# A change to a kernel

A Trainium2 kernel in Tile. Each change is traced through the code before it is run; then its result is given, and at the end why.

## The inputs

From the reference program:

~~~python
D_MODEL = 2048
BATCH = 1
SEQ = 256
DEPTH = 1
PLE_DIM = 256
ATTN_HEADS = 8
ATTN_HEAD_DIM = 128
ATTN_BLOCK = 128
MLSTM_HEADS = 4
MLSTM_QK_DIM = 128
MLSTM_V_DIM = 256
MLSTM_CHUNK = 64
CONV_WIDTH = 4
ATTN_WIDTH = ATTN_HEADS * ATTN_HEAD_DIM
MLSTM_QK_WIDTH = MLSTM_HEADS * MLSTM_QK_DIM
MLSTM_WIDTH = MLSTM_HEADS * MLSTM_V_DIM
MIX_WIDTH = ATTN_WIDTH + MLSTM_WIDTH
D_FF = -(-8 * D_MODEL // (3 * 256)) * 256
IN_WIDTHS = (ATTN_WIDTH, ATTN_WIDTH, ATTN_WIDTH, ATTN_HEADS,
             MLSTM_QK_WIDTH, MLSTM_QK_WIDTH, MLSTM_WIDTH, MLSTM_HEADS, MLSTM_HEADS, MLSTM_WIDTH)
IN_COLS = sum(IN_WIDTHS)
EPS = 1e-6
kernel_name = 'fox_mlstm_parallel_hybrid_block'
_first_inputs = setup_inputs
_narrow_inputs = setup_inputs
~~~

The reference program's inputs, by name, type and shape:

~~~text
x: float32 [1, 256, 2048]
p: float32 [1, 1, 256, 256]
w_norm_mix: float32 [1, 2048]
w_in: float32 [1, 2048, 6160]
fox_f_bias: float32 [1, 8]
q_norm_w: float32 [1, 128]
k_norm_w: float32 [1, 128]
mlstm_conv_w: float32 [1, 4, 1024]
mlstm_conv_b: float32 [1, 1024]
mlstm_i_bias: float32 [1, 4]
mlstm_f_bias: float32 [1, 4]
mlstm_out_norm_w: float32 [1, 1024]
w_out: float32 [1, 2048, 2048]
w_norm_ffn: float32 [1, 2048]
w_ffn_gate: float32 [1, 2048, 5632]
w_ffn_up: float32 [1, 2048, 5632]
w_ffn_down: float32 [1, 5632, 2048]
w_norm_ple: float32 [1, 2048]
w_ple_gate: float32 [1, 2048, 2048]
w_ple_proj: float32 [1, 256, 2048]
w_ple_post_norm: float32 [1, 2048]
~~~

## The kernel

This version passes the check below. Parts that the changes do not touch are left out, as marked.

~~~python
from contextlib import ExitStack, contextmanager
import concourse.bass as bass
import concourse.tile as tile
from concourse import mybir
from concourse.masks import make_identity
F32 = mybir.dt.float32
F32R = mybir.dt.float32r
BF16 = mybir.dt.bfloat16
I32 = mybir.dt.int32
AF = mybir.ActivationFunctionType
ALU = mybir.AluOpType
AX = mybir.AxisListType
P = 128
EPS = 1e-6
NEG = -1e30
def block_kernel(ctx, tc, x, p, w_norm_mix, w_in, fox_f_bias, q_norm_w, k_norm_w, conv_w, conv_b,
                 i_bias, f_bias, out_norm_w, w_out, w_norm_ffn, w_gate, w_up, w_down, w_norm_ple,
                 w_ple_gate, w_ple_proj, w_ple_post, out):
    nc = tc.nc
    x, p, out = x[0], p[0, 0], out[0]
    w_in, w_out, w_gate, w_up, w_down = w_in[0], w_out[0], w_gate[0], w_up[0], w_down[0]
    w_ple_gate, w_ple_proj = w_ple_gate[0], w_ple_proj[0]
    D = x.shape[1]
    DFF = w_gate.shape[1]
    KD = D // P
    const = ctx.enter_context(tc.tile_pool(name="const", bufs=1))
    res = ctx.enter_context(tc.tile_pool(name="res", bufs=1))
    act = ctx.enter_context(tc.tile_pool(name="act", bufs=8))
    wpool = ctx.enter_context(tc.tile_pool(name="wpool", bufs=4))
    quads = ctx.enter_context(tc.tile_pool(name="quads", bufs=1))
    small = ctx.enter_context(tc.tile_pool(name="small", bufs=2))
    dram = ctx.enter_context(tc.tile_pool(name="dram", bufs=2, space=bass.MemoryType.DRAM))
    ps = ctx.enter_context(tc.tile_pool(name="ps", bufs=2, space=bass.MemoryType.PSUM))
    ident = const.tile([P, P], F32, name="ident")
    make_identity(nc, ident)
    zeros = quads.tile([P, 1024], BF16, name="tq")[:, 0:512]
    nc.vector.memset(zeros, 0.0)
    busy = ps.tile([P, 512], F32, name="sc")
    def keep_busy(n):
        for _ in range(n):
            nc.tensor.matmul(busy, zeros[:, 0:P], zeros, start=True, stop=True)
    keep_busy(6)
    xres = res.tile([P, 2, D], F32, name="xres")
    x_v = x.rearrange("(b p) k -> p b k", p=P)
    rows_a = const.tile([16, P], F32, name="rows_a")
    def load_x(c0, c1):
        nc.sync.dma_start(out=xres[:, :, c0:c1], in_=x_v[:, :, c0:c1])
    rows_b = const.tile([82, P], F32, name="rows_b")
    def load_rows_b():
        r0 = 0
        for src in (w_norm_ffn[0], w_norm_ple[0], out_norm_w[0], conv_w[0].rearrange("t c -> (t c)"), conv_b[0],
                    q_norm_w[0], k_norm_w[0]):
            nr = src.shape[0] // P
            nc.sync.dma_start(out=rows_b[r0:r0 + nr, :], in_=src.rearrange("(a c) -> a c", c=P))
            r0 += nr
        for c0, src in ((0, fox_f_bias[0]), (8, f_bias[0]), (12, i_bias[0])):
            nc.sync.dma_start(out=gb[:, c0:c0 + src.shape[0]], in_=src.partition_broadcast(P))
    gb = const.tile([P, 16], F32, name="gb")
    vec_a = const.tile([P, 16], F32, name="vec_a")
    vec_b = const.tile([P, 82], F32, name="vec_b")
    def load_vec(rows, vec, n):
        t = ps.tile([P, 512], F32, name="tr")
        nc.tensor.transpose(t[:, 0:n], rows, ident[0:n, 0:n])
        nc.vector.tensor_copy(vec, t[:, 0:n])
    v_ffn, v_ple, v_on, v_cw, v_cb = 0, 16, 32, 40, 72
    v_q, v_k = 80, 81
    @contextmanager
    def in_order(engines):
        traced = nc.cur_bb.bb.instructions
        start = len(traced)
        yield
        last = {}
        for ins in list(traced[start:]):
            if ins.engine in engines:
                if ins.engine in last:
                    tc.add_manual_dep(ins, last[ins.engine].name,
                                      mybir.DependencyInfo(mybir.DependencyClass.NoSync, mybir.DependencyReason.DATA),
                                      reason="in_order")
                last[ins.engine] = ins
    def rsqrt(y, ss, scale, shape):
        v = small.tile(shape, F32, name="rs_v")
        t = small.tile(shape, F32, name="rs_t")
        nc.vector.tensor_scalar(v, ss, scale, EPS, ALU.mult, ALU.add)
        nc.vector.tensor_scalar(t.bitcast(I32), v.bitcast(I32), 1, None, ALU.logical_shift_right)
        nc.vector.tensor_scalar(y.bitcast(I32), t.bitcast(I32), -1, 0x5f3759df, ALU.mult, ALU.add)
        for _ in range(3):
            nc.vector.tensor_tensor(t, y, y, op=ALU.mult)
            nc.vector.scalar_tensor_tensor(t, v, -0.5, t, op0=ALU.mult, op1=ALU.mult)
            nc.vector.scalar_tensor_tensor(y, t, 1.5, y, op0=ALU.add, op1=ALU.mult)
    def sumsq(dst, src):
        sq = small.tile([P, 512], BF16, name="sq")
        n = src.shape[-1]
        nc.scalar.activation(sq[:, 0:n], src, AF.Square, accum_out=dst)
    def new_act():
        return (act.tile([P, 4, 256], F32R, name="act_h"), act.tile([P, 4, 256], F32R, name="act_l"))
    def split(dst, k, nk, src, scales=None):
        def part(a, k, nk):
            v = a[:, k:k + nk, :]
            return v if len(src.shape) == 3 else v.rearrange("p k (t r) -> p k t r", r=32)
        if scales is None:
            hi, lo = part(dst[0], k, nk), part(dst[1], k, nk)
            nc.scalar.copy(hi, src)
            nc.vector.tensor_tensor(lo, src, hi.bitcast(F32), op=ALU.subtract)
            return
        for j in range(nk):
            nc.scalar.activation(part(dst[0], k + j, 1), src[:, j:j + 1], AF.Copy, scale=scales[j])
        for j in range(nk):
            nc.vector.scalar_tensor_tensor(part(dst[1], k + j, 1), src[:, j:j + 1], scales[j],
                                           part(dst[0], k + j, 1).bitcast(F32), op0=ALU.mult, op1=ALU.subtract)
    bg = []
    class Task:
        def __init__(self, steps, after=()):
            self.steps, self.after, self.done = steps, after, False
            bg.append(self)
        def step(self):
            said = next(self.steps, bg)
            if said is bg:
                self.done = True
                bg.remove(self)
            return said
    def advance(count):
        for t in [t for t in bg if all(a.done for a in t.after)]:
            if count and t.step() is not held:
                count -= 1
    made_by = {}
    def transpose_pair(srcs):
        t = ps.tile([P, 2, 256], F32, name="tr")
        for j in range(2):
            for b in range(2):
                nc.tensor.transpose(t[:, j, b * P:(b + 1) * P], srcs(b, j), ident)
        return t
    def transpose_in(dst, srcs, k0, n, scales=None):
        for j0 in range(0, n, 2):
            if j0:
                yield
            t = transpose_pair(lambda b, j: srcs(b, j0 + j))
            split(dst, k0 + j0, 2, t, scales and scales[j0:j0 + 2])
    held = []
    def transposed(srcs, gap=2):
        while held:
            yield held
        held.append(srcs)
        t = quads.tile([P, 2, 4, 4, 32], F32, name="tq")
        for b in range(2):
            nc.vector.transpose(t[:, b], srcs(b).rearrange("p (k j c) -> p j k c", k=4, j=4))
        yield
        d = dram.tile([4, 32, 2, 4, P], F32, name="swap")
# ... lines 148 to 150 left out
        for _ in range(gap):
            yield
        q = quads.tile([P, 8, 4, 32], F32, name="quad")
        nc.gpsimd.dma_start(out=q.rearrange("p t k r -> p (t k r)"), in_=d.rearrange("j c b i e -> (j c) (b i e)"))
        for _ in range(gap):
            yield
        return q.rearrange("p t k r -> p k t r")
    def split_by_blocks(dst, srcs, scales=None, gap=2):
        tv = yield from transposed(srcs, gap)
        for k in range(0, 4, 2):
            split(dst, k, 2, tv[:, k:k + 2], scales and scales[k:k + 2])
            if not k:
                yield
        held.pop()
    def load_piece(w, kt, nk, c0, n):
        wr = wpool.tile([P, 1024], F32, name="wr")[:, 0:nk * n].rearrange("p (k n) -> p k n", k=nk)
        nc.sync.dma_start(out=wr, in_=w[kt * P:(kt + nk) * P, c0:c0 + n].rearrange("(k p) n -> p k n", p=P))
        return wr
    def halves(wr):
        k, n = wr.shape[1:]
        wh, wl = (wpool.tile([P, 1024], F32R, name=name)[:, 0:k * n].rearrange("p (k n) -> p k n", k=k)
                  for name in ("wh", "wl"))
        nc.scalar.copy(wh, wr)
        nc.vector.tensor_tensor(wl, wr, wh.bitcast(F32), op=ALU.subtract)
        return wh, wl
    def linear(w, acts, c0, n, pieces=None, before=None, load=None, width=2):
        po = [ps.tile([P, 512], F32, name=f"acc{b}") for b in range(2)]
        total = w.shape[0] // P
        if pieces is None:
            step = 1024 // n if n < 512 else 2
            pieces = [(k, min(step, total - k)) for k in range(0, total, step)]
        count = 0
        ready = []
        def fetch(i):
            kt, nk = pieces[i]
            if load is not None:
                load(kt)
            ready.append(halves(load_piece(w, kt, nk, c0, n)))
        for i, (kt, nk) in enumerate(pieces):
            if before is None:
                advance(width)
                fetch(i)
            else:
                if i == 0:
                    fetch(0)
                    before(kt)
                if i + 1 < len(pieces):
                    fetch(i + 1)
                if i:
                    before(kt)
            wh, wl = ready[i]
            for j in range(nk):
                ah, al = acts[(kt + j) // 4]
                while id(ah) in made_by and not made_by[id(ah)].done:
                    advance(2)
                kk = (kt + j) % 4
                count += 1
                for b in range(2):
                    s = slice(b * P, (b + 1) * P)
                    nc.tensor.matmul(po[b][:, 0:n], ah[:, kk, s], wh[:, j, :], start=count == 1, stop=False)
                    nc.tensor.matmul(po[b][:, 0:n], ah[:, kk, s], wl[:, j, :], start=False, stop=False)
                    nc.tensor.matmul(po[b][:, 0:n], al[:, kk, s], wh[:, j, :], start=False, stop=count == total)
        return [t[:, 0:n] for t in po]
    with tc.tile_pool(name="mixp", bufs=1) as mp:
        acts_x = [new_act() for _ in range(4)]
        qs_w = const.tile([P, 1], F32, name="qs_w")
        ss_x = const.tile([P, 2, 4], F32, name="ss_x")
        rstd1 = const.tile([P, 2], F32, name="rstd1")
        x_cols = {1: 256, **{k: 256 + k * 128 for k in range(2, KD - 2, 2)}}
        def x_cols_at(kt):
            if kt in x_cols:
                load_x(x_cols[kt], x_cols[kt] + 256)
        x_pairs = iter(range(0, KD, 2))
        def x_pair():
            k = next(x_pairs, None)
            if k is not None:
                for _ in transpose_in(acts_x[k // 4], lambda b, j: xres[:, b, (k + j) * P:(k + j + 1) * P], k % 4, 2,
                                      [vec_a[:, k + j:k + j + 1] for j in range(2)]):
                    pass
        def x_piece(kt):
            x_pair()
            if kt == 0:
                keep_busy(3)
            if kt >= 4:
                x_square()
        squares = iter([(c, b) for c in range(4) for b in range(2)])
        def x_square():
            c, b = next(squares)
            sumsq(ss_x[:, b, c:c + 1], xres[:, b, c * 512:(c + 1) * 512])
        def x_stats():
            x_square()
            x_square()
            ssr = small.tile([P, 2], F32, name="ssr")
            nc.vector.tensor_reduce(ssr, ss_x, axis=AX.X, op=ALU.add)
            rsqrt(rstd1, ssr, 1.0 / D, [P, 2])
        tasks = {}
        def params():
            load_rows_b()
            yield
            yield
            load_vec(rows_b, vec_b, 82)
            nc.vector.tensor_scalar(qs_w, vec_b[:, v_q:v_q + 1], float(P) ** -0.5, None, ALU.mult)
        def quad(name, bufs):
            return mp.tile([P, 4, 256], F32, name=name, bufs=bufs)
        def qk_norm(s, dT, vec):
            ss = small.tile([P, 2, 4], F32, name="ss_qk")
            rr = small.tile([P, 2, 4], F32, name="r_qk")
            for b in range(2):
                sq = mp.tile([P, 512], F32, name="sqf")
# ... lines 260 to 270 left out
            held.pop()
        def qk_proj(c0, which, before=None):
            first = [(0, 1), (1, 1)] + [(k, 2) for k in range(2, KD, 2)]
            if before is None:
# ... lines 275 to 290 left out
        sA = mp.tile([P, 2, 1032], F32, name="m8", bufs=3)
        sB = mp.tile([P, 2, 1032], F32, name="sB")
# ... lines 293 to 296 left out
        u = mp.tile([P, 8, 259], F32, name="m8", bufs=3)
        cv = mp.tile([P, 8, 256], F32, name="m8", bufs=3)
# ... lines 299 to 324 left out
        ones = mp.tile([P, P], F32, name="ones")
        Ut = mp.tile([P, P], F32, name="Ut")
        Uc = mp.tile([P, P], F32, name="Uc")
        Un = mp.tile([P, P], F32, name="Un")
        Ch = mp.tile([P, P], F32, name="Ch")
        sel = mp.tile([P, 12], F32R, name="sel")
        identb = mp.tile([P, P], BF16, name="identb")
        maskb2 = mp.tile([P, 2, P], BF16, name="maskb")
# ... lines 333 to 345 left out
        sel0 = mp.tile([P, 12], F32, name="sel0")
# ... lines 347 to 351 left out
        z, iz, za, zs, zt, nl = (mp.tile([P, 2, 12], F32, name=n) for n in ("z", "iz", "za", "zs", "zt", "nl"))
        R = mp.tile([P, 384], F32R, name="R")
        ncT = mp.tile([P, 2, 4], F32, name="ncT")
        nBT = mp.tile([P, 2, 4], F32, name="nBT")
        nc.gpsimd.memset(iz, 0.0)
        nc.gpsimd.memset(R.bitcast(F32), 0.0)
        def gates():
# ... lines 359 to 377 left out
            pr = ps.tile([P, 512], F32, name="tr")
# ... lines 379 to 386 left out
            pt = ps.tile([P, 512], F32, name="tr")
# ... lines 388 to 395 left out
        NK = (P, 2 * P)
        def keys(t, b):
            return t[:, 0:P] if b == 0 else t[:, P:3 * P]
        def bias_mm(t, h):
            nc.tensor.matmul(t[:, 0:3 * P], sel[:, h:h + 1].broadcast_to([P, P]), R, start=True, stop=False)
        def mask_mm(t):
            nc.tensor.matmul(t.rearrange("p (a c) -> p a c", c=P)[:, 0:3:2, :], identb, maskb2, start=False, stop=True)
        def transpose_probs(src):
            t = ps.tile([P, 512], F32, name="tr")
            nc.tensor.transpose(t[:, 0:128], src[:, 0, 0:P], ident)
            nc.tensor.transpose(t[:, 128:256], src[:, 1, 0:P], ident)
            nc.tensor.transpose(t[:, 256:384], src[:, 1, P:2 * P], ident)
            d = mp.tile([P, 384], F32, name="probT", bufs=2)
            nc.scalar.copy(d, t[:, 0:384])
            return d
        ssh = mp.tile([P, 2, 4], F32, name="ssh")
        rh = mp.tile([P, 2, 4], F32, name="rh")
        def mlstm(h):
            pD = ps.tile([P, 512], F32, name="sc")
            bias_mm(pD, 8 + h)
            mask_mm(pD)
            pS = ps.tile([P, 512], F32, name="sc")
            for b in range(2):
                nc.tensor.matmul(keys(pS, b), cv[:, h, b * P:(b + 1) * P], cv[:, 4 + h, 0:NK[b]], start=True, stop=True)
            mx = small.tile([P, 2], F32, name="mx")
            eb = small.tile([P, 2], F32, name="eb")
            em = small.tile([P, 2], F32, name="em")
            den = small.tile([P, 2], F32, name="den")
# ... lines 424 to 429 left out
            W = mp.tile([P, 2, 256], F32, name="prob", bufs=2)
# ... lines 431 to 438 left out
            WT = transpose_probs(W)
            yield
            ph = ps.tile([P, 2, 256], F32, name="tr")
            vs = slice(h * 256, (h + 1) * 256)
            nc.tensor.matmul(ph[:, 0, :], WT[:, 0:128], sB[:, 0, vs], start=True, stop=True)
            nc.tensor.matmul(ph[:, 1, :], WT[:, 128:256], sB[:, 0, vs], start=True, stop=False)
            nc.tensor.matmul(ph[:, 1, :], WT[:, 256:384], sB[:, 1, vs], start=False, stop=True)
            for b in range(2):
                nc.scalar.activation(hm[:, b, vs], ph[:, b, :], AF.Copy, scale=den[:, b:b + 1])
                sumsq(ssh[:, b, h:h + 1], hm[:, b, vs])
        hm = mp.tile([P, 2, 1024], F32, name="m8", bufs=3)
        def hm_norm():
            rsqrt(rh, ssh, 1.0 / 256, [P, 2, 4])
            yield
        heads = [Task(mlstm(h), [gates_done] + convs) for h in range(4)]
        hm_done = Task(hm_norm(), heads)
        acts_m = [None] * 4
        def attn(h, qT, kT, v):
            t = ps.tile([P, 512], F32, name="sc")
            bias_mm(t, h)
            for b in range(2):
                nc.tensor.matmul(keys(t, b), qT[:, h % 4, b * P:(b + 1) * P], kT[:, h % 4, 0:NK[b]], start=False, stop=False)
            mask_mm(t)
            nm = small.tile([P, 2], F32, name="nm")
            rsum = small.tile([P, 2], F32, name="rsum")
            pb = mp.tile([P, 2, 256], F32, name="prob", bufs=2)
            for b in range(2):
                nc.vector.tensor_reduce(nm[:, b:b + 1], keys(t, b), axis=AX.X, op=ALU.max, negate=True)
                nc.scalar.activation(pb[:, b, 0:NK[b]], keys(t, b), AF.Exp, bias=nm[:, b:b + 1],
                                     accum_out=rsum[:, b:b + 1])
            nc.vector.reciprocal(rsum, rsum)
            for b in range(2):
                nc.vector.tensor_scalar(pb[:, b, 0:NK[b]], pb[:, b, 0:NK[b]], rsum[:, b:b + 1], None, ALU.mult)
            yield
            pT = transpose_probs(pb)
            yield
            o = ps.tile([P, 1, 256], F32, name="tr")
            vs = slice((h % 4) * P, (h % 4 + 1) * P)
            nc.tensor.matmul(o[:, 0, :], v[:, 0, vs], pT[:, 0:256], start=True, stop=False)
            nc.tensor.matmul(o[:, 0, 128:256], v[:, 1, vs], pT[:, 256:384], start=False, stop=True)
            split(acts_m[h // 4], h % 4, 1, o)
        for half in range(2):
            (qT, q_done), (kT, k_done) = (qk_proj(512, "q"), qk_proj(1536, "k")) if half else (q0, k0)
            po = linear(w_in, acts_x, 2048 + half * 512, 512)
            v = mp.tile([P, 2, 512], F32, name="v", bufs=2)
            for b in range(2):
                nc.scalar.activation(v[:, b, :], po[b], AF.Copy, scale=rstd1[:, b:b + 1])
            acts_m[half] = new_act()
            for h in range(4):
                made_by[id(acts_m[half][0])] = Task(attn(half * 4 + h, qT, kT, v), [q_done, k_done, gates_done])
        sg = mp.tile([P, 2, 1024], F32, name="m8", bufs=3)
        def gated(c, po):
            for b in range(2):
                nc.scalar.activation(sg[:, b, c * 512:(c + 1) * 512], po[b], AF.Sigmoid, scale=rstd1[:, b:b + 1])
            for b in range(2):
                for h in (2 * c, 2 * c + 1):
                    vs = slice(h * 256, (h + 1) * 256)
                    nc.vector.scalar_tensor_tensor(sg[:, b, vs], hm[:, b, vs], rh[:, b, h:h + 1], sg[:, b, vs],
                                                   op0=ALU.mult, op1=ALU.mult)
            yield
            scales = [vec_b[:, v_on + c * 4 + j:v_on + c * 4 + j + 1] for j in range(4)]
            if c == 0:
                yield from split_by_blocks(acts_m[2], lambda b: sg[:, b, 0:512], scales)
            else:
                yield from transpose_in(acts_m[3], lambda b, j: sg[:, b, 512 + j * P:512 + (j + 1) * P], 0, 4, scales)
        for c in range(2):
            po = linear(w_in, acts_x, 5136 + c * 512, 512)
            acts_m[2 + c] = new_act()
            made_by[id(acts_m[2 + c][0])] = Task(gated(c, po), [hm_done])
        def residual(w, acts, voff, name, pieces=None):
            ss = const.tile([P, 2, 4], F32, name="ss_" + name)
            rstd = const.tile([P, 2], F32, name="rstd_" + name)
            def after(c, dst):
                scales = [vec_b[:, voff + c * 4 + j:voff + c * 4 + j + 1] for j in range(4)]
                if c == 3 and name == "ple":
                    yield from transpose_in(dst, lambda b, j: xres[:, b, c * 512 + j * P:c * 512 + (j + 1) * P], 0, 4, scales)
                else:
                    yield from split_by_blocks(dst, lambda b: xres[:, b, c * 512:(c + 1) * 512], scales, 1 if c == 3 else 2)
                for b in range(2):
                    sumsq(ss[:, b, c:c + 1], xres[:, b, c * 512:(c + 1) * 512])
                if c == 3:
                    ssr = small.tile([P, 2], F32, name="ssr")
                    nc.vector.tensor_reduce(ssr, ss, axis=AX.X, op=ALU.add)
                    rsqrt(rstd, ssr, 1.0 / D, [P, 2])
            nxt = []
            for c in range(4):
                cs = slice(c * 512, (c + 1) * 512)
                po = linear(w, acts, c * 512, 512, pieces=pieces, width=1 if pieces else 2)
                for b in range(2):
                    nc.vector.tensor_tensor(xres[:, b, cs], po[b], xres[:, b, cs], op=ALU.add)
                nxt.append(new_act())
                made_by[id(nxt[c][0])] = Task(after(c, nxt[c]))
            return nxt, rstd
        acts_h, rstd2 = residual(w_out, acts_m, v_ffn, "ffn")
    NG = DFF // 512
    with tc.tile_pool(name="ffnp", bufs=1) as fp:
        acts_g = []
        def after_up(dst, gg):
            yield from split_by_blocks(dst, lambda b: gg[b])
        seven = (1, 2)
        first_order, later_order = (0, 3, 4, 1, 5, 2, 6, 7), (0, 3, 1, 4, 5, 2, 6, 7)
        forms = {}
        def make_forms(p):
            while held:
                yield held
            held.append(p)
            h, l = acts_h[p // 2]
            k = 2 * (p % 2)
            fa = quads.tile([P, 2, 2, P], F32, name="tq")
            fh = fp.tile([P, 4, P], F32R, name=f"fh{p}")
            fl = fp.tile([P, 4, P], F32R, name=f"fl{p}")
            nc.vector.tensor_tensor(fa.rearrange("p k b t -> p k (b t)"), h[:, k:k + 2, :].bitcast(F32),
                                    l[:, k:k + 2, :].bitcast(F32), op=ALU.add)
            yield
            f = quads.tile([P, 4, P], F32, name="quad")
            a11, a12, a21, a22 = fa[:, 0, 0], fa[:, 1, 0], fa[:, 0, 1], fa[:, 1, 1]
            nc.vector.scalar_tensor_tensor(f[:, 0], a21, -1.0, a22, op0=ALU.mult, op1=ALU.subtract)
            nc.vector.scalar_tensor_tensor(f[:, 1], f[:, 0], -1.0, a11, op0=ALU.mult, op1=ALU.subtract)
            nc.vector.tensor_tensor(f[:, 2], a11, a21, op=ALU.subtract)
            nc.vector.tensor_tensor(f[:, 3], a12, f[:, 1], op=ALU.subtract)
            yield
            nc.scalar.copy(fh, f)
            nc.vector.tensor_tensor(fl, f, fh.bitcast(F32), op=ALU.subtract)
            forms[p] = {"P1": (h[:, k, 0:P], l[:, k, 0:P]), "P2": (h[:, k + 1, 0:P], l[:, k + 1, 0:P]),
                        "P4": (h[:, k + 1, P:2 * P], l[:, k + 1, P:2 * P]),
                        **{n: (fh[:, i], fl[:, i]) for i, n in enumerate(("P5", "P6", "P7", "P3"))}}
            held.pop()
            yield
        def plain_unit(c, p, acts):
            w2 = [halves(load_piece(w, 2 * p, 2, c * 512, 512)) for w in (w_gate, w_up)]
            out = []
            for j in range(2):
                h, l = acts
                k = 2 * (p % 2) + j
                for b in range(2):
                    t = slice(b * P, (b + 1) * P)
                    for i in range(2):
                        out.append((("P2", "P3", "P4", "P8")[2 * b + i], (h[:, k, t], l[:, k, t]),
                                    (w2[i][0][:, j, :], w2[i][1][:, j, :])))
            return out
        def seven_unit(c, p):
            ra, rb = (load_piece(w, 2 * p, 2, c * 512, 512) for w in (w_gate, w_up))
            t12 = fp.tile([P, 2, 512], F32, name="wt", bufs=2)
            nc.vector.tensor_tensor(t12[:, 0], ra[:, 0], rb[:, 0], op=ALU.subtract)
            nc.vector.tensor_tensor(t12[:, 1], t12[:, 0], rb[:, 1], op=ALU.add)
            t34 = fp.tile([P, 2, 512], F32, name="wt", bufs=2)
            nc.vector.tensor_tensor(t34[:, 0], t12[:, 1], ra[:, 0], op=ALU.subtract)
            nc.vector.tensor_tensor(t34[:, 1], ra[:, 1], t12[:, 1], op=ALU.subtract)
            ah, al = halves(ra)
            h12, l12 = halves(t12)
            bh, bl = halves(rb[:, 1:2])
            h34, l34 = halves(t34)
            right = {"P1": (ah[:, 0], al[:, 0]), "P6": (h12[:, 1], l12[:, 1]), "P5": (h12[:, 0], l12[:, 0]),
                     "P2": (ah[:, 1], al[:, 1]), "P7": (h34[:, 0], l34[:, 0]), "P4": (h34[:, 1], l34[:, 1]),
                     "P3": (bh[:, 0], bl[:, 0])}
            return [(n, forms[p][n], v) for n, v in right.items()]
        def gate_up(c):
            own, shared = (("acc0", "acc1"), ("tr", "sc"))[::1 - 2 * (c % 2)]
            tags = {"P1": own[0], "P6": own[0], "P7": own[1], "P5": own[1],
                    "P2": shared[0], "P3": shared[1], "P4": shared[0], "P8": shared[1]}
            order = first_order if c == 0 else later_order
            left = {"P1": len(seven), "P6": len(seven), "P7": len(seven), "P5": len(seven), "P8": 16 - 2 * len(seven),
                    **{n: 16 - len(seven) for n in ("P2", "P3", "P4")}}
            bank, t1, qr, su = {}, None, None, None
            for p in order:
                advance(1)
                if p in seven:
                    while p not in forms:
                        advance(1)
                    unit = seven_unit(c, p)
                else:
                    h = acts_h[p // 2]
                    unit = plain_unit(c, p, h)
                    while id(h[0]) in made_by and not made_by[id(h[0])].done:
                        advance(2)
                advance(1)
                for n, (lh, ll), (rh, rl) in unit:
                    first = n not in bank
                    if first:
                        bank[n] = ps.tile([P, 512], F32, name=tags[n])
                    left[n] -= 1
                    nc.tensor.matmul(bank[n], lh, rh, start=first, stop=False)
                    nc.tensor.matmul(bank[n], lh, rl, start=False, stop=False)
                    nc.tensor.matmul(bank[n], ll, rh, start=False, stop=left[n] == 0)
                if su is None and left["P1"] == 0:
                    while held:
                        advance(1)
                    t1 = fp.tile([P, 512], F32, name="sg", bufs=2)
                    nc.scalar.copy(t1, bank["P1"])
                    qr = quads.tile([P, 2, 512], F32, name="quad")
                    nc.vector.tensor_tensor(qr[:, 0], bank["P6"], t1, op=ALU.add)
                    nc.vector.tensor_tensor(qr[:, 1], bank["P7"], qr[:, 0], op=ALU.add)
                    su = quads.tile([P, 2, 512], F32, name="tq")
                    for i in range(2):
                        nc.vector.tensor_tensor(su[:, i], bank["P5"], qr[:, i], op=ALU.add)
            gg = [fp.tile([P, 512], F32, name=f"gg{b}") for b in range(2)]
            nc.vector.tensor_tensor(gg[0], bank["P2"], t1, op=ALU.add)
            nc.vector.tensor_tensor(gg[1], bank["P4"], qr[:, 1], op=ALU.add)
            nc.vector.tensor_tensor(su[:, 0], bank["P3"], su[:, 0], op=ALU.add)
            nc.vector.tensor_tensor(su[:, 1], bank["P8"], su[:, 1], op=ALU.add)
            for b in range(2):
                r = rstd2[:, b:b + 1]
                sg = fp.tile([P, 512], F32, name="sg", bufs=2)
                nc.scalar.activation(sg, gg[b], AF.Sigmoid, scale=r)
                nc.vector.scalar_tensor_tensor(gg[b], gg[b], r, sg, op0=ALU.mult, op1=ALU.mult)
                nc.vector.scalar_tensor_tensor(gg[b], su[:, b], r, gg[b], op0=ALU.mult, op1=ALU.mult)
            return gg
        for c in range(NG):
            if c == 0:
                for kp in seven:
                    Task(make_forms(kp), [made_by[id(acts_h[kp // 2][0])]])
            gg = gate_up(c)
            if c < 4:
                acts_g.append(new_act())
            else:
                acts_g.append((fp.tile([P, 4, 256], F32R, name=f"gh{c}"), fp.tile([P, 4, 256], F32R, name=f"gl{c}")))
            made_by[id(acts_g[c][0])] = Task(after_up(acts_g[c], gg))
        acts_p = [fp.tile([P, 2, 256], F32R, name="wt", bufs=2) for _ in range(2)]
        def load_p():
            yield
            yield
            p_sb = fp.tile([P, 512], F32, name="gg0").rearrange("p (b k) -> p b k", b=2)
            nc.sync.dma_start(out=p_sb, in_=p.rearrange("(b p) k -> p b k", p=P))
            for _ in range(6):
                yield
            yield from transpose_in(acts_p, lambda b, j: p_sb[:, b, j * P:(j + 1) * P], 0, 2)
        made_by[id(acts_p[0])] = Task(load_p())
        e = []
        def e_norm():
            ss_e = const.tile([P, 2, 4], F32, name="ss_e")
            rstd_e = const.tile([P, 2], F32, name="rstd_e")
            for c in range(4):
                for b in range(2):
                    sumsq(ss_e[:, b, c:c + 1], e[c][:, b, :])
                yield
            ssr = small.tile([P, 2], F32, name="ssr")
            nc.vector.tensor_reduce(ssr, ss_e, axis=AX.X, op=ALU.add)
            rsqrt(rstd_e, ssr, 1.0 / D, [P, 2])
            for c in range(4):
                cs = slice(c * 512, (c + 1) * 512)
                wpost = fp.tile([P, 512], F32, name="sg", bufs=2)
                nc.sync.dma_start(out=wpost, in_=w_ple_post[0, cs].partition_broadcast(P))
                for b in range(2):
                    yield
                    nc.vector.scalar_tensor_tensor(e[c][:, b, :], e[c][:, b, :], rstd_e[:, b:b + 1], wpost,
                                                   op0=ALU.mult, op1=ALU.mult)
        def e_chunks():
            for c in range(4):
                po = linear(w_ple_proj, [acts_p], c * 512, 512)
                e.append(act.tile([P, 2, 512], F32, name="act_h"))
                for b in range(2):
                    nc.scalar.copy(e[c][:, b, :], po[b])
            Task(e_norm())
        order = [(k, 2) for k in list(range(16, 4 * NG, 2)) + list(range(0, 16, 2))]
        acts_h3, rstd3 = residual(w_down, acts_g, v_ple, "ple", pieces=order)
        e_chunks()
        out_v = out.rearrange("(b p) n -> p b n", p=P)
        for c0, n in ((0, 512), (512, 512), (1024, 512), (1536, 256), (1792, 256)):
            cs = slice(c0, c0 + n)
            po = linear(w_ple_gate, acts_h3, c0, n)
            for b in range(2):
                g = fp.tile([P, 512], F32, name=f"gg{b}")[:, 0:n]
                nc.scalar.activation(g, po[b], AF.Sigmoid, scale=rstd3[:, b:b + 1])
                nc.vector.tensor_tensor(g, g, e[c0 // 512][:, b, c0 % 512:c0 % 512 + n], op=ALU.mult)
                nc.vector.tensor_tensor(g, g, xres[:, b, cs], op=ALU.add)
                (nc.scalar if b else nc.sync).dma_start(out=out_v[:, b, cs], in_=g)
_INS = ['x', 'p', 'w_norm_mix', 'w_in', 'fox_f_bias', 'q_norm_w', 'k_norm_w', 'mlstm_conv_w', 'mlstm_conv_b',
        'mlstm_i_bias', 'mlstm_f_bias', 'mlstm_out_norm_w', 'w_out', 'w_norm_ffn', 'w_ffn_gate', 'w_ffn_up',
        'w_ffn_down', 'w_norm_ple', 'w_ple_gate', 'w_ple_proj', 'w_ple_post_norm']
_OUTS = [((1, 256, 2048), 'float32')]
def kernel(**inputs):
    import numpy as _np
    import concourse.bacc as _bacc
    import concourse.tile as _tile
    from concourse import mybir as _mybir
    from concourse.bass_utils import run_bass_kernel_spmd as _run
    nc = _bacc.Bacc("TRN2", target_bir_lowering=False, num_devices=1, dynamic_dma_scratch_size=2048)
    arrays, args = {}, []
    for name in _INS:
        a = _np.ascontiguousarray(inputs[name])
        arrays[f"in_{name}_dram"] = a
        args.append(nc.dram_tensor(f"in_{name}_dram", a.shape, _mybir.dt.from_np(a.dtype), kind="ExternalInput").ap())
    for i, (shape, dtype) in enumerate(_OUTS):
        dt = _mybir.dt.from_np(_np.dtype(dtype))
        args.append(nc.dram_tensor(f"out_{i}_dram", shape, dt, kind="ExternalOutput").ap())
    with _tile.TileContext(nc) as tc, ExitStack() as ctx:
        block_kernel(ctx, tc, *args)
    r = _run(nc, [arrays], core_ids=[0])
    return r.results[0]["out_0_dram"]
~~~

## The check

Each version is built for the chip and then run in the instruction-level simulator with its race detector on. The run must end, and the outputs must be finite and agree with the reference within bounds. A version can fail by a data race, a semaphore race, a deadlock, NaN or inf, wrong values, a read of memory that it has not written, or a refusal by the build. The simulator fills memory that was never written with NaN and refuses most reads of bytes that still belong to an earlier tile. Tile gives a tile its slot at its first write; tiles of one tag take their slots in the order in which the code first writes them, while other ready work may be reordered; a deadlock over slots is found when the kernel is built.

## Change 1, to the kernel above

~~~diff
--- before.py
+++ after.py
@@ -173,8 +173,8 @@
         nc.scalar.copy(wh, wr)
         nc.vector.tensor_tensor(wl, wr, wh.bitcast(F32), op=ALU.subtract)
         return wh, wl
-    def linear(w, acts, c0, n, pieces=None, before=None, load=None, width=2):
-        po = [ps.tile([P, 512], F32, name=f"acc{b}") for b in range(2)]
+    def linear(w, acts, c0, n, pieces=None, before=None, load=None, width=2, banks=("acc0", "acc1")):
+        po = [ps.tile([P, 512], F32, name=t) for t in banks]
         total = w.shape[0] // P
         if pieces is None:
             step = 1024 // n if n < 512 else 2
@@ -505,7 +505,7 @@
             po = linear(w_in, acts_x, 5136 + c * 512, 512)
             acts_m[2 + c] = new_act()
             made_by[id(acts_m[2 + c][0])] = Task(gated(c, po), [hm_done])
-        def residual(w, acts, voff, name, pieces=None):
+        def residual(w, acts, voff, name, half=None):
             ss = const.tile([P, 2, 4], F32, name="ss_" + name)
             rstd = const.tile([P, 2], F32, name="rstd_" + name)
             def after(c, dst):
@@ -522,10 +522,13 @@
                     rsqrt(rstd, ssr, 1.0 / D, [P, 2])
             nxt = []
             for c in range(4):
-                cs = slice(c * 512, (c + 1) * 512)
-                po = linear(w, acts, c * 512, 512, pieces=pieces, width=1 if pieces else 2)
-                for b in range(2):
-                    nc.vector.tensor_tensor(xres[:, b, cs], po[b], xres[:, b, cs], op=ALU.add)
+                if half is None:
+                    cs = slice(c * 512, (c + 1) * 512)
+                    po = linear(w, acts, c * 512, 512)
+                    for b in range(2):
+                        nc.vector.tensor_tensor(xres[:, b, cs], po[b], xres[:, b, cs], op=ALU.add)
+                elif c % 2 == 0:
+                    half(c // 2)
                 nxt.append(new_act())
                 made_by[id(nxt[c][0])] = Task(after(c, nxt[c]))
             return nxt, rstd
@@ -535,18 +538,59 @@
         acts_g = []
         def after_up(dst, gg):
             yield from split_by_blocks(dst, lambda b: gg[b])
-        seven = (1, 2)
-        first_order, later_order = (0, 3, 4, 1, 5, 2, 6, 7), (0, 3, 1, 4, 5, 2, 6, 7)
+        for c in range(NG):
+            pg = linear(w_gate, acts_h, c * 512, 512, width=1)
+            gg = [None, None]
+            for b in range(2):
+                gg[b] = fp.tile([P, 512], F32, name=f"gg{b}")
+                r = rstd2[:, b:b + 1]
+                nc.scalar.activation(gg[b], pg[b], AF.Sigmoid, scale=r)
+                nc.vector.scalar_tensor_tensor(gg[b], pg[b], r, gg[b], op0=ALU.mult, op1=ALU.mult)
+            pu = linear(w_up, acts_h, c * 512, 512, width=1)
+            for b in range(2):
+                nc.vector.scalar_tensor_tensor(gg[b], pu[b], rstd2[:, b:b + 1], gg[b], op0=ALU.mult, op1=ALU.mult)
+            if c < 4:
+                acts_g.append(new_act())
+            else:
+                acts_g.append((fp.tile([P, 4, 256], F32R, name=f"gh{c}"), fp.tile([P, 4, 256], F32R, name=f"gl{c}")))
+            made_by[id(acts_g[c][0])] = Task(after_up(acts_g[c], gg))
+        e = []
+        def e_norm():
+            ss_e = const.tile([P, 2, 4], F32, name="ss_e")
+            rstd_e = const.tile([P, 2], F32, name="rstd_e")
+            for c in range(4):
+                for b in range(2):
+                    sumsq(ss_e[:, b, c:c + 1], e[c][:, b, :])
+                yield
+            ssr = small.tile([P, 2], F32, name="ssr")
+            nc.vector.tensor_reduce(ssr, ss_e, axis=AX.X, op=ALU.add)
+            rsqrt(rstd_e, ssr, 1.0 / D, [P, 2])
+            for c in range(4):
+                cs = slice(c * 512, (c + 1) * 512)
+                wpost = fp.tile([P, 512], F32, name="wt", bufs=2)
+                nc.sync.dma_start(out=wpost, in_=w_ple_post[0, cs].partition_broadcast(P))
+                for b in range(2):
+                    yield
+                    nc.vector.scalar_tensor_tensor(e[c][:, b, :], e[c][:, b, :], rstd_e[:, b:b + 1], wpost,
+                                                   op0=ALU.mult, op1=ALU.mult)
+        def e_chunks():
+            for c in range(4):
+                po = linear(w_ple_proj, [acts_p], c * 512, 512, banks=("tr", "sc"))
+                e.append(act.tile([P, 2, 512], F32, name="act_h"))
+                for b in range(2):
+                    nc.scalar.copy(e[c][:, b, :], po[b])
+            Task(e_norm())
+        seven = (8, 10, 12, 14, 16)
+        orders = ((9, 11, 13, 15, 17, 18, 19, 8, 0, 1, 10, 2, 3, 12, 20, 21, 14, 4, 5, 16, 6, 7),
+                  (9, 11, 8, 13, 15, 17, 10, 18, 19, 0, 12, 1, 2, 3, 14, 4, 5, 16, 20, 21, 6, 7))
         forms = {}
-        def make_forms(p):
+        def make_forms(p, fh, fl):
             while held:
                 yield held
             held.append(p)
-            h, l = acts_h[p // 2]
+            h, l = acts_g[p // 2]
             k = 2 * (p % 2)
             fa = quads.tile([P, 2, 2, P], F32, name="tq")
-            fh = fp.tile([P, 4, P], F32R, name=f"fh{p}")
-            fl = fp.tile([P, 4, P], F32R, name=f"fl{p}")
             nc.vector.tensor_tensor(fa.rearrange("p k b t -> p k (b t)"), h[:, k:k + 2, :].bitcast(F32),
                                     l[:, k:k + 2, :].bitcast(F32), op=ALU.add)
             yield
@@ -564,11 +608,11 @@
                         **{n: (fh[:, i], fl[:, i]) for i, n in enumerate(("P5", "P6", "P7", "P3"))}}
             held.pop()
             yield
-        def plain_unit(c, p, acts):
-            w2 = [halves(load_piece(w, 2 * p, 2, c * 512, 512)) for w in (w_gate, w_up)]
+        def plain_unit(c, p):
+            w2 = [halves(load_piece(w_down, 2 * p, 2, c + i * 512, 512)) for i in range(2)]
+            h, l = acts_g[p // 2]
             out = []
             for j in range(2):
-                h, l = acts
                 k = 2 * (p % 2) + j
                 for b in range(2):
                     t = slice(b * P, (b + 1) * P)
@@ -577,7 +621,7 @@
                                     (w2[i][0][:, j, :], w2[i][1][:, j, :])))
             return out
         def seven_unit(c, p):
-            ra, rb = (load_piece(w, 2 * p, 2, c * 512, 512) for w in (w_gate, w_up))
+            ra, rb = (load_piece(w_down, 2 * p, 2, c + i * 512, 512) for i in range(2))
             t12 = fp.tile([P, 2, 512], F32, name="wt", bufs=2)
             nc.vector.tensor_tensor(t12[:, 0], ra[:, 0], rb[:, 0], op=ALU.subtract)
             nc.vector.tensor_tensor(t12[:, 1], t12[:, 0], rb[:, 1], op=ALU.add)
@@ -592,24 +636,39 @@
                      "P2": (ah[:, 1], al[:, 1]), "P7": (h34[:, 0], l34[:, 0]), "P4": (h34[:, 1], l34[:, 1]),
                      "P3": (bh[:, 0], bl[:, 0])}
             return [(n, forms[p][n], v) for n, v in right.items()]
-        def gate_up(c):
-            own, shared = (("acc0", "acc1"), ("tr", "sc"))[::1 - 2 * (c % 2)]
+        acts_p = [fp.tile([P, 2, 256], F32R, name=f"gg{i}") for i in range(2)]
+        def load_p():
+            p_sb = fp.tile([P, 2, 256], F32, name="wt", bufs=2)
+            nc.sync.dma_start(out=p_sb, in_=p.rearrange("(b p) k -> p b k", p=P))
+            for _ in range(6):
+                yield
+            yield from transpose_in(acts_p, lambda b, j: p_sb[:, b, j * P:(j + 1) * P], 0, 2)
+        def down_half(c):
+            own, shared = (("acc0", "acc1"), ("tr", "sc"))[::1 - 2 * c]
             tags = {"P1": own[0], "P6": own[0], "P7": own[1], "P5": own[1],
                     "P2": shared[0], "P3": shared[1], "P4": shared[0], "P8": shared[1]}
-            order = first_order if c == 0 else later_order
-            left = {"P1": len(seven), "P6": len(seven), "P7": len(seven), "P5": len(seven), "P8": 16 - 2 * len(seven),
-                    **{n: 16 - len(seven) for n in ("P2", "P3", "P4")}}
-            bank, t1, qr, su = {}, None, None, None
-            for p in order:
+            n7, n8 = len(seven), 2 * (len(orders[c]) - len(seven))
+            left = {"P1": n7, "P6": n7, "P7": n7, "P5": n7, "P8": n8, "P2": n7 + n8, "P3": n7 + n8, "P4": n7 + n8}
+            bank, done = {}, False
+            c1, c2 = slice(c * 1024, c * 1024 + 512), slice(c * 1024 + 512, (c + 1) * 1024)
+            if c == 0:
+                late = new_act()
+                for i, q in enumerate(seven):
+                    if i < 3:
+                        dst = [fp.tile([P, 4, P], F32R, name=f"f{n}{i}") for n in "hl"]
+                    else:
+                        dst = [t.rearrange("p k (a b) -> p (k a) b", a=2)[:, 4 * (i - 3):4 * (i - 2)] for t in late]
+                    Task(make_forms(q, *dst), [made_by[id(acts_g[q // 2][0])]])
+            for q in orders[c]:
                 advance(1)
-                if p in seven:
-                    while p not in forms:
+                if q in seven:
+                    while q not in forms:
                         advance(1)
-                    unit = seven_unit(c, p)
+                    unit = seven_unit(c * 1024, q)
                 else:
-                    h = acts_h[p // 2]
-                    unit = plain_unit(c, p, h)
-                    while id(h[0]) in made_by and not made_by[id(h[0])].done:
+                    unit = plain_unit(c * 1024, q)
+                    h = acts_g[q // 2][0]
+                    while not made_by[id(h)].done:
                         advance(2)
                 advance(1)
                 for n, (lh, ll), (rh, rl) in unit:
@@ -620,10 +679,11 @@
                     nc.tensor.matmul(bank[n], lh, rh, start=first, stop=False)
                     nc.tensor.matmul(bank[n], lh, rl, start=False, stop=False)
                     nc.tensor.matmul(bank[n], ll, rh, start=False, stop=left[n] == 0)
-                if su is None and left["P1"] == 0:
+                if not done and left["P1"] == 0:
+                    done = True
                     while held:
                         advance(1)
-                    t1 = fp.tile([P, 512], F32, name="sg", bufs=2)
+                    t1 = fp.tile([P, 512], F32, name="wt", bufs=2)
                     nc.scalar.copy(t1, bank["P1"])
                     qr = quads.tile([P, 2, 512], F32, name="quad")
                     nc.vector.tensor_tensor(qr[:, 0], bank["P6"], t1, op=ALU.add)
@@ -631,66 +691,14 @@
                     su = quads.tile([P, 2, 512], F32, name="tq")
                     for i in range(2):
                         nc.vector.tensor_tensor(su[:, i], bank["P5"], qr[:, i], op=ALU.add)
-            gg = [fp.tile([P, 512], F32, name=f"gg{b}") for b in range(2)]
-            nc.vector.tensor_tensor(gg[0], bank["P2"], t1, op=ALU.add)
-            nc.vector.tensor_tensor(gg[1], bank["P4"], qr[:, 1], op=ALU.add)
-            nc.vector.tensor_tensor(su[:, 0], bank["P3"], su[:, 0], op=ALU.add)
-            nc.vector.tensor_tensor(su[:, 1], bank["P8"], su[:, 1], op=ALU.add)
-            for b in range(2):
-                r = rstd2[:, b:b + 1]
-                sg = fp.tile([P, 512], F32, name="sg", bufs=2)
-                nc.scalar.activation(sg, gg[b], AF.Sigmoid, scale=r)
-                nc.vector.scalar_tensor_tensor(gg[b], gg[b], r, sg, op0=ALU.mult, op1=ALU.mult)
-                nc.vector.scalar_tensor_tensor(gg[b], su[:, b], r, gg[b], op0=ALU.mult, op1=ALU.mult)
-            return gg
-        for c in range(NG):
-            if c == 0:
-                for kp in seven:
-                    Task(make_forms(kp), [made_by[id(acts_h[kp // 2][0])]])
-            gg = gate_up(c)
-            if c < 4:
-                acts_g.append(new_act())
-            else:
-                acts_g.append((fp.tile([P, 4, 256], F32R, name=f"gh{c}"), fp.tile([P, 4, 256], F32R, name=f"gl{c}")))
-            made_by[id(acts_g[c][0])] = Task(after_up(acts_g[c], gg))
-        acts_p = [fp.tile([P, 2, 256], F32R, name="wt", bufs=2) for _ in range(2)]
-        def load_p():
-            yield
-            yield
-            p_sb = fp.tile([P, 512], F32, name="gg0").rearrange("p (b k) -> p b k", b=2)
-            nc.sync.dma_start(out=p_sb, in_=p.rearrange("(b p) k -> p b k", p=P))
-            for _ in range(6):
-                yield
-            yield from transpose_in(acts_p, lambda b, j: p_sb[:, b, j * P:(j + 1) * P], 0, 2)
-        made_by[id(acts_p[0])] = Task(load_p())
-        e = []
-        def e_norm():
-            ss_e = const.tile([P, 2, 4], F32, name="ss_e")
-            rstd_e = const.tile([P, 2], F32, name="rstd_e")
-            for c in range(4):
-                for b in range(2):
-                    sumsq(ss_e[:, b, c:c + 1], e[c][:, b, :])
-                yield
-            ssr = small.tile([P, 2], F32, name="ssr")
-            nc.vector.tensor_reduce(ssr, ss_e, axis=AX.X, op=ALU.add)
-            rsqrt(rstd_e, ssr, 1.0 / D, [P, 2])
-            for c in range(4):
-                cs = slice(c * 512, (c + 1) * 512)
-                wpost = fp.tile([P, 512], F32, name="sg", bufs=2)
-                nc.sync.dma_start(out=wpost, in_=w_ple_post[0, cs].partition_broadcast(P))
-                for b in range(2):
-                    yield
-                    nc.vector.scalar_tensor_tensor(e[c][:, b, :], e[c][:, b, :], rstd_e[:, b:b + 1], wpost,
-                                                   op0=ALU.mult, op1=ALU.mult)
-        def e_chunks():
-            for c in range(4):
-                po = linear(w_ple_proj, [acts_p], c * 512, 512)
-                e.append(act.tile([P, 2, 512], F32, name="act_h"))
-                for b in range(2):
-                    nc.scalar.copy(e[c][:, b, :], po[b])
-            Task(e_norm())
-        order = [(k, 2) for k in list(range(16, 4 * NG, 2)) + list(range(0, 16, 2))]
-        acts_h3, rstd3 = residual(w_down, acts_g, v_ple, "ple", pieces=order)
+                    nc.vector.tensor_tensor(xres[:, 0, c1], xres[:, 0, c1], t1, op=ALU.add)
+                    nc.vector.tensor_tensor(xres[:, 1, c1], xres[:, 1, c1], qr[:, 1], op=ALU.add)
+                    nc.vector.tensor_tensor(xres[:, :, c2], xres[:, :, c2], su, op=ALU.add)
+                    if c:
+                        made_by[id(acts_p[0])] = Task(load_p())
+            for n, b, cs in (("P2", 0, c1), ("P4", 1, c1), ("P3", 0, c2), ("P8", 1, c2)):
+                nc.vector.tensor_tensor(xres[:, b, cs], bank[n], xres[:, b, cs], op=ALU.add)
+        acts_h3, rstd3 = residual(w_down, acts_g, v_ple, "ple", half=down_half)
         e_chunks()
         out_v = out.rearrange("(b p) n -> p b n", p=P)
         for c0, n in ((0, 512), (512, 512), (1024, 512), (1536, 256), (1792, 256)):
~~~

### Trace

1. The hunks, in order.
- `linear`: new argument `banks`, the PSUM tags of `po`.
- `residual`: `pieces` becomes `half`; with `half`, even `c` calls `half(c // 2)`.
- Gate and up become plain `linear` calls writing `gg0`, `gg1` (pool `fp`, bufs 1).
- `e_norm`: `wpost` takes tag `wt`. `e_chunks` uses banks `tr`, `sc`.
- `seven`, `orders`: 22 pairs of `w_down`; `make_forms` reads `acts_g` and receives `fh`, `fl`.
- `plain_unit`, `seven_unit`: columns `c + i * 512` of `w_down`.
- `acts_p` takes `gg0`/`gg1`, `p_sb` takes `wt`.
- `down_half`: eight PSUM banks, `late = new_act()`, `fh0..2`/`fl0..2`, `t1` on `wt`, sums added into `xres`; `load_p` starts in half 1.

2. Do the counts fit? D_FF = 5632, so NG = 11, 44 k-tiles, 22 pairs. `orders[0]` holds 0 to 7, 8 to 19, 20, 21: 22 distinct values, and `orders[1]` holds the same set. n7 = 5, n8 = 34. A plain unit emits P2, P3, P4, P8 once per `j`, so 17 × 2 = 34; a seven unit adds one each to P2, P3, P4, giving 39. Every `stop` falls on the last product.

3. Is the algebra right? With B11 = `ra[:, 0]`, B21 = `ra[:, 1]`, B12 = `rb[:, 0]`, B22 = `rb[:, 1]`, the old gate and up roles are columns `c1` and `c2`. `c1` block 0 gets P1 + P2, block 1 gets `qr[:, 1]` + P4, `c2` gets `su[:, 0]` + P3 and `su[:, 1]` + P8. Block 0 of `c1` is a11·B11 + a12·B21 plus the plain terms, as required. For block 0 of `c2`: P6 + P1 + P5 + P3 with f0 = −a21−a22, f1 = a21+a22−a11, f3 = a12−f1. The B11 coefficient is f1 + a11 + f0 = 0, B12 gets −f1−f0 = a11, B22 gets f1+f3 = a12. This is correct.

4. SBUF in `fp`, per partition. Before: `fh1,2`/`fl1,2` 8192, `wt` 8192, `sg` 4096, `gg` 4096, `gh`/`gl` 57344, total 81920. After: six form tiles 12288, `wt` 8192, `gg` 4096, `gh`/`gl` 57344, total 81920. The pool does not grow. `late` viewed as `[P, 8, 128]` is cut into rows 0:4 (q=14) and 4:8 (q=16), both in range, and is float32r like `fh`.

5. Slots of `act_h` (8). In the gate loop `acts_h` holds four and `acts_g[0..3]` four. `late` is first written in `make_forms(14)`, after all `acts_h` readers are traced, so a slot frees. After half 0, `nxt0` and `nxt1` make seven live, `nxt2` eight. `nxt3` is written after half 1 has traced its last reads of `acts_g` and `late`, and so are the four `e` tiles: four `nxt` plus four `e` is eight. `act_l` follows the same count without `e`.

6. PSUM. In half 0, P1/P6 take both `acc0` slots, P7/P5 both `acc1`, P2/P4 `tr`, P3/P8 `sc`. Does a background task need `tr` meanwhile? `after_up` for chunk 10, `make_forms` and `after(0)`, `after(1)` use `split_by_blocks` or plain vector work; lines 148 to 150 of `transposed` are left out, and the printed part has no PSUM tile. In half 1 shared is `acc`, freed by half 0's `done` block; own is `tr`/`sc`, freed by half 0's final adds. `load_p` starts after the P1, P6, P7, P5 reads, so its `tr` tile finds a slot being released.

7. The tags `quad` and `tq` (bufs 1). `while held: advance(1)` precedes `qr` and `su`, and both are now consumed within the block by the adds into `xres`. Does a task with `held` read `xres` too early? `after(0)`, `after(1)` are created after `half(0)` and read columns 0:1024; half 1 writes 1024:2048. `after(2)`, `after(3)` are created after `half(1)` returns.

8. Tag `wt`. `t12`, `t34` are read by `halves` inside the unit. `t1` is read out within the `done` block. `p_sb` comes next, then two `wpost` at a time, each read before the next but one is written.

9. Tags `gg0`/`gg1` in the gate loop. Chunk c+1 writes `gg[b]` right after the gate `linear`, whereas `gate_up` wrote it after 16 `advance(1)` calls. Has `after_up(c)` read the old `gg` by then? The gate `linear` makes 8 calls of `advance(1)`, and the first step of `transposed` reads both `gg[b]` once `held` is empty. For c = 0, the gate `linear` waits on `made_by` of each `acts_h`, and the up `linear` gives eight more steps. `after_up` takes 1 + 2 + 2 + 2 = 7 printed steps, so it ends within the next gate `linear`. `acts_p` on `gg` is written long after chunk 10 was read, and the final `g` follows `e_chunks`, the last reader of `acts_p`.

10. Does `load_p` finish before `e_chunks` reads `acts_p`? `linear` looks up `id(ah)` with `ah = acts_p[0]`, registered in half 1, and loops `advance(2)` until done. After q=16 there remain four pairs, eight advances: six yields (the DMA in the first), then the transposes and split at step 7, which also ends the task. `acts_p` in `gg` is `[P, 2, 256]` float32r, 2 KiB, equal to the tag size. The first writers are ScalarE and VectorE in `split`.

11. Can `while q not in forms` or `while held` spin? In half 0 `bg` starts with `after_up(10)`, then five form tasks whose producers (chunks 4 to 8) are done. A task returning `held` costs no count. `held` is a list and `yield held` is tested by identity, so the holder always steps. `not made_by[id(h)].done` has an entry for every `acts_g`.

12. `e_chunks` on `tr`/`sc` beside `after(3)`. With `acts_p` done, each `linear` has one piece: `advance(2)`, then six... twelve matmuls traced together, then the two copies. `po[0]` is created before `advance`, but gets its slot at the first matmul, after any `transpose_pair` tile of that step, which `split` reads in the same step. No `tr` tile stays open across a yield here, so no slot cycle forms. `after(2)` and `after(3)` each get four steps; the final `linear` waits for the rest.

13. Is `rstd3` or `e` read early? The first final `linear` waits until `after(3)` is done, which traces `rsqrt`. `e_norm` needs 4 + 8 + 1 steps, and chunk 0 is scaled for b=0 at step 6 and b=1 at step 7. The first final `linear` has 8 pieces with `advance(2)`. `after(2)` (gap 2, 7 steps) has 3 left and `after(3)` (2 steps) is done in `e_chunks`, so at most two tasks share width 2 and `e_norm` gets all 8 steps. Chunk 1 needs step 9, reached in the second `linear`. Both reads follow their scaling.

14. New operands. The gate product reads one PSUM tensor `pg[b]` with SBUF scalar `r`. The Trainium skill (PSUM — Partial Sum Buffer) allows VectorE one PSUM tensor input; each final add has one bank and `xres`. It also warns that ScalarE and VectorE on one bank collide; here the vector op reads `gg[b]`, which the Sigmoid writes, so it follows it.

15. Weighing. No count, slot or ordering fault was found, and space is unchanged. The riskiest new access is the `tr` tile of `load_p` inside half 1, closed by creating the task only after the `done` block has read P1 and P6. A slot deadlock remains the main residual risk, with rounding from five seven-product pairs behind it. The forecast is a pass.

Verdict before the run: it passes the check (chance of passing: 77 in 100).

### Result

The version read memory that it had not written, or went out of bounds.

~~~text
RuntimeError: Attempt to read data for sbuf tensor ss_ple_7233 (id: 1242) accessed memory that's partially uninitialized
~~~

## Trying a fix

The message names `ss_ple` as partly unwritten at a read; 7233 is the suffix of its name and 1242 its id. Its reader is `tensor_reduce(ssr, ss, ...)` in `after(3)`. Change 1 queues `after(2)` and `after(3)` back to back, because `elif c % 2 == 0` leaves no `linear` between them. `after(3)` takes two steps through `transpose_in` and never tests `held`. `after(2)` likely takes seven and writes `ss[:, b, 2:3]` in the last. The second `advance(2)` of `e_chunks` thus traces the reduction first, with two of eight sums missing. The repair must order the reduction in `after(3)` behind `after(2)`. A `Task` dependency does so at the source and keeps the paired halves. In "ffn" `held` keeps the four tasks in order, and `hm_norm` already depends on `heads`.

~~~diff
--- before.py
+++ after.py
@@ -531,5 +531,6 @@
                     half(c // 2)
                 nxt.append(new_act())
-                made_by[id(nxt[c][0])] = Task(after(c, nxt[c]))
+                made_by[id(nxt[c][0])] = Task(after(c, nxt[c]),
+                                              [made_by[id(nxt[2][0])]] if half is not None and c == 3 else ())
             return nxt, rstd
         acts_h, rstd2 = residual(w_out, acts_m, v_ffn, "ffn")
~~~

All eight sums now precede the reduction. `after(2)` gets four steps in `e_chunks` and three in the first final `linear`; `after(3)` follows at pieces 3 and 4, before piece 6 needs it and before `rstd3` is read. `e_norm` still gets eight steps there, since at most two tasks share width 2. `nxt[3]` is written after the `e` tiles, but `act_h` still holds eight. No space is added. A later fault hidden by this one is the main risk. Chance of passing: 89 in 100.

The patched version passed the check.

The pass confirms that `ss_ple` is complete once `after(3)` waits for `after(2)`, and the check found no second fault; the patched version was not run on a chip. The patch cures the fault and keeps the paired halves. It gives up the overlap of `after(3)`'s transposes with `after(2)`: only the `tensor_reduce` needed that order. The count of seven steps rests partly on left-out lines of `transposed`. No other place needs mending.

## Why change 1 failed

The rule comes from the code and the message: a read of a shared tile that is traced before one of its writers does not wait for that writer, so it reads what the bytes held before, which here was never written. In the passing kernel the `linear` for chunk 3, with 22 `advance(1)` calls, stood between the two tasks. A chip would be harmed too: `rstd3` would be built from stale SBUF bytes in place of chunk 2's sums, and it scales the final Sigmoid.

The trace in hindsight. Step 13 held both deciding numbers and did not compare them: "`after(2)` (gap 2, 7 steps) has 3 left and `after(3)` (2 steps) is done in `e_chunks`". For `rstd3` it asked only whether the read comes after `rsqrt` is traced, and assumed that a finished `after(3)` implies a complete `ss`. The printed `after` shows that the `c == 3` branch reduces the whole of `ss`, while each task writes only its own column.

Step 7 noted that both tasks are created after `half(1)` returns but checked only `xres`; no step listed the `advance` calls that went away with the per-chunk `linear`. Step 12 is false in "`after(2)` and `after(3)` each get four steps": in the failing version `after(3)` ends at its second. Step 15's "No count, slot or ordering fault was found" rested on these gaps.

To carry over. When a change removes the work that stepped background tasks between their creation, count each task's yields again. Check that a task which reduces a shared statistics tile traces that read after every sibling task has traced its write.
